# Two-layer hybrid network of recurrent, attention and Fourier mixers with feed-forward blocks

A Trainium2 kernel in Tile, and a series of changes to it. Each change is traced through the code, then its result is given.

The kernel keeps the residual stream `h` and its split copies `xh` and `xl` in SBUF, and runs projections whose weights `wunit` streams in and splits into high and low parts. In `mixer_even` generators interleave three kinds of work: projections, the recurrent heads of `hgrn_head`, and a 32-block attention pipeline that takes one head step and three `fill` steps per round. Inside `manual_schedule` the PE executes in the order in which the code emits its instructions, while the other engines may be reordered. Work buffers come from `self.t` with the slot counts in `TMP`, and the eight PSUM banks are divided into three `mm`, two `ps`, two `pa` and one `pc`. A tile that finds no free slot waits until every user of an earlier tile of its tag is done.

## The inputs

The reference program's inputs, by name, type and shape:

~~~text
x: float32 [1, 512, 1024]
ev_w_in: float32 [1, 1024, 3592]
ev_fox_bf: float32 [1, 8]
hgrn_lb: float32 [3, 512]
ev_hgrn_norm_g: float32 [1, 128]
ev_w_out: float32 [1, 1024, 1024]
od_w_in: float32 [1, 1024, 2560]
od_conv_w: float32 [1, 4, 512]
od_conv_b: float32 [1, 512]
od_gate_a_w: float32 [1, 8, 64, 64]
od_gate_a_b: float32 [1, 512]
od_gate_x_w: float32 [1, 8, 64, 64]
od_gate_x_b: float32 [1, 512]
od_lru_lambda: float32 [1, 512]
od_w_out: float32 [1, 1024, 1024]
ffn_w13: float32 [2, 1024, 5632]
ffn_w2: float32 [2, 2816, 1024]
ln_g: float32 [2, 2, 1024]
ln_b: float32 [2, 2, 1024]
p_2: float32 [2, 1, 512, 256]
positions_2: int32 [1, 512]
ffn1_norm_2: float32 [2, 1024]
ffn1_w_gate_2: float32 [2, 1024, 2816]
ffn1_w_up_2: float32 [2, 1024, 2816]
ffn1_w_down_2: float32 [2, 2816, 1024]
mix_norm_2: float32 [2, 1024]
w_in_2: float32 [2, 1024, 1744]
mla_q_norm_2: float32 [2, 384]
mla_w_uq_2: float32 [2, 384, 768]
mla_kv_norm_2: float32 [2, 256]
mla_w_ukv_2: float32 [2, 256, 1024]
mlstm_conv_w_2: float32 [2, 5, 256]
mlstm_conv_b_2: float32 [2, 256]
mlstm_w_q_2: float32 [2, 4, 64, 64]
mlstm_w_k_2: float32 [2, 4, 64, 64]
mlstm_i_bias_2: float32 [2, 2, 4]
mlstm_f_bias_2: float32 [2, 2, 4]
mlstm_head_norm_2: float32 [2, 256]
mlstm_skip_2: float32 [2, 256]
fnet_w_2: float32 [2, 4, 64, 64]
fnet_b_2: float32 [2, 256]
w_out_2: float32 [2, 1024, 1024]
ffn2_norm_2: float32 [2, 1024]
ffn2_w_gate_2: float32 [2, 1024, 2816]
ffn2_w_up_2: float32 [2, 1024, 2816]
ffn2_w_down_2: float32 [2, 2816, 1024]
ple_gate_norm_2: float32 [2, 1024]
ple_w_gate_2: float32 [2, 1024, 1024]
ple_w_proj_2: float32 [2, 256, 1024]
ple_post_norm_2: float32 [2, 1024]
final_norm_2: float32 [1024]
~~~

## The kernel

This version passes the check below. Parts that the changes do not touch are left out, as marked.

~~~python
from contextlib import ExitStack
from itertools import chain, repeat
import numpy as np
import concourse.bass as bass
import concourse.tile as tile
from concourse import mybir
from concourse._compat import with_exitstack
F32 = mybir.dt.float32
F32R = mybir.dt.float32r
BF16 = mybir.dt.bfloat16
U8 = mybir.dt.uint8
I32 = mybir.dt.int32
AF = mybir.ActivationFunctionType
ALU = mybir.AluOpType
AX = mybir.AxisListType
S = 512
D = 1024
FF = 2816
NF = FF // 128
NEG = -1e30
ALPHA = 4.0 ** 0.25
EPS1 = 1e-5
EPS2 = 1e-6
MAGIC = 12582912.0
LEVELS = (64, 32, 16, 8, 4, 2, 1)
TMP = {"fa": 2, "ft": 2, "fh": 2, "sq": 2, "sqa": 1, "rsa": 1, "rsrow": 2}
def _t_units(w, kts):
    k, m = w.shape
    a = w.reshape(k // 128, 128, m // 128, 128).transpose(2, 1, 0, 3)
    out = []
    for mt in range(m // 128):
        k0 = 0
        for n in kts:
            out.append(a[mt, :, k0:k0 + n, :].reshape(128, n * 128))
            k0 += n
    return out
def _v_units(w, per):
    k, n = w.shape
    a = w.reshape(k // 128, 128, n).transpose(1, 0, 2)
    return [a[:, i:i + per, :].reshape(128, per * n) for i in range(0, k // 128, per)]
def _cols(v):
    v = np.asarray(v)
    lead = int(np.prod(v.shape[:-1])) if v.ndim > 1 else 1
    return v.reshape(lead, v.shape[-1] // 128, 128).transpose(2, 0, 1).reshape(128, -1)
def _rows8(v):
    a = np.zeros((128, 1), v.dtype)
    a[: v.size, 0] = v.reshape(-1)
    return a
def _pair_blocks(w):
    n = w.shape[0]
    return w.reshape(n // 2, 2, 64, 64).transpose(1, 2, 0, 3).reshape(128, n // 2 * 64)
def pack_weights(x):
    units = {}
    def put(name, lst):
        for i, u in enumerate(lst):
            units[(name, i)] = u
    w = x["ev_w_in"][0]
    sec = [w[:, i * 512:(i + 1) * 512] for i in range(7)]
    for n, i in (("qa", 0), ("fa", 1), ("ga", 3), ("qb", 4), ("kb", 5)):
        put(n, _t_units(sec[i], (8,)))
    put("ia", _v_units(sec[2], 2))
    put("vb", _v_units(sec[6], 2))
    fb = w[:, 3584:3592].reshape(8, 128, 8).transpose(1, 0, 2).reshape(128, 64)
    put("fb", [fb])
# ... lines 65 to 68 left out
    for n, i in (("xr", 0), ("gr", 1), ("qd", 2), ("kd", 3)):
        put(n, _t_units(sec[i], (8,)))
    put("vd", _v_units(sec[4], 2))
    put("od_oa", _t_units(x["od_w_out"][0][:512], (4,)))
    put("od_ob", _t_units(x["od_w_out"][0][512:], (4,)))
# ... lines 74 to 133 left out
def pack_blocks(x):
    parts = {"ga": _pair_blocks(x["od_gate_a_w"][0]), "gx": _pair_blocks(x["od_gate_x_w"][0])}
    for i in range(2):
        parts[f"mq{i}"] = _pair_blocks(x["mlstm_w_q_2"][i])
        parts[f"mk{i}"] = _pair_blocks(x["mlstm_w_k_2"][i])
        parts[f"fw{i}"] = _pair_blocks(x["fnet_w_2"][i])
    where, off = {}, 0
    for k, a in parts.items():
        where[k] = (off, a.shape[1])
        off += a.shape[1]
    return where, np.ascontiguousarray(np.concatenate(list(parts.values()), axis=1))
def make_consts():
    p = np.arange(128)[:, None]
# ... lines 147 to 151 left out
    c["inv"] = np.tile(inv.astype(np.float32), 4)[:, None]
    c["sgn"] = np.where((p % 64) < 32, -1.0, 1.0)
    c["fox"] = np.where(f > p, NEG, 0.0)
    for m in LEVELS:
        blk = (p // (2 * m)) == (f // (2 * m))
        c[f"L{m}"] = blk & ((p // m) % 2 == 0) & ((f // m) % 2 == 1)
# ... lines 158 to 171 left out
    for k, a in c.items():
        where[k] = (off, a.shape[1])
        off += a.shape[1]
    arr = np.concatenate([np.asarray(a, np.float32) for a in c.values()], axis=1)
    s = np.arange(512)
    ang = 2.0 * np.pi * ((s[:, None] * s[None, :]) % 512) / 512.0
# ... lines 178 to 180 left out
    alt = np.tile(np.where(np.arange(257) % 2 == 0, sc, -sc), (128, 1))
    dft = np.concatenate([dft, alt], axis=1)
    return where, np.ascontiguousarray(arr), np.ascontiguousarray(dft.astype(np.float32))
class K:
    def __init__(self, ctx, tc, aps, wwhere, swhere, bwhere, cwhere, debug=None):
# ... lines 186 to 188 left out
        E = ctx.enter_context
        P = lambda name, bufs: E(tc.tile_pool(name=name, bufs=bufs))
# ... lines 191 to 195 left out
        self.mm = E(tc.tile_pool(name="mm", bufs=3, space=bass.MemoryType.PSUM))
        self.pss = E(tc.tile_pool(name="ps", bufs=2, space=bass.MemoryType.PSUM))
        self.pa = E(tc.tile_pool(name="pa", bufs=2, space=bass.MemoryType.PSUM))
        self.pc = E(tc.tile_pool(name="pc", bufs=1, space=bass.MemoryType.PSUM))
    def sc(self, name, i=0, n=1):
        o, _ = self.sw[name]
        return self.smalls[:, o + i:o + i + n]
    def cn(self, name):
        return self.cts[name]
    def load_consts(self, pool, names):
        o = self.cw[names[0]][0]
        n = sum(self.cw[k][1] for k in names)
        t = self.t("rsrow")[:, :n] if pool is None else pool.tile([128, n], F32, name="c_" + names[0])
        self.nc.gpsimd.dma_start(t, self.aps["consts"][:, o:o + n])
        for k in names:
            a, m = self.cw[k]
            self.cts[k] = t[:, a - o:a - o + m]
        return t
    def as_bf16(self, pool, name):
        src = self.cn(name)
        t = pool.tile([128, src.shape[-1]], BF16, name="b_" + name)
        self.nc.vector.tensor_copy(t, src)
        return t
    def acc(self):
        return self.mm.tile([128, S], F32, tag="mm", name="mm")
    def ps(self, which):
        if which == "m":
            return self.acc()
        pool = {"s": self.pss, "a": self.pa, "c": self.pc}[which]
        return pool.tile([128, S], F32, tag="p" + which, name="p" + which)
    def t(self, tag):
        return self.tmp.tile([128, S], F32, tag=tag, name=tag, bufs=TMP[tag])
    def tap(self, name, ap):
        if self.debug is not None and name in self.debug:
            self.nc.sync.dma_start(self.debug[name], ap)
    def setup(self):
        nc, tc = self.nc, self.tc
        xT = self.aps["x"]
        self.h = [self.res.tile([128, S], F32, name=f"h{i}") for i in range(8)]
        self.xh = [self.res.tile([128, S], F32R, name=f"xh{i}") for i in range(8)]
        self.xl = [self.res.tile([128, S], F32R, name=f"xl{i}") for i in range(8)]
# ... lines 237 to 239 left out
        self.smalls = self.const.tile([128, n], F32, name="smalls")
        nc.scalar.dma_start(self.smalls, self.aps["smalls"])
        self.cts = {}
        self.load_consts(self.const, ["ident", "selneg", "inv", "sgn"])
        for i in range(8):
            self.split(self.h[i], self.xh[i], self.xl[i])
        self.ident = self.cn("ident")
        self.ones = self.const.tile([128, 128], F32, name="ones")
        nc.vector.memset(self.ones, 1.0)
        self.onesD = self.const.tile([128, 128], F32, name="onesD")
        nc.vector.memset(self.onesD, 1.0 / D)
        self.identb = self.const.tile([128, 128], BF16, name="identb")
        nc.vector.tensor_copy(self.identb, self.ident)
        self.selb = self.const.tile([128, 8], BF16, name="selb")
        nc.vector.tensor_copy(self.selb, self.cn("selneg"))
    def split(self, src, hi, lo, scale=None):
        nc = self.nc
        if scale is None:
            nc.scalar.copy(hi, src)
            nc.vector.tensor_tensor(lo, src, hi.bitcast(F32), op=ALU.subtract)
        else:
            nc.scalar.activation(hi, src, AF.Copy, scale=scale)
            nc.vector.scalar_tensor_tensor(lo, src, scale, hi.bitcast(F32), op0=ALU.mult, op1=ALU.subtract)
    def stack(self, w, src, tag, dup, scale=None):
        nc = self.nc
        st = [w.tile([128, S], F32R, name=f"{tag}{e}", bufs=2) for e in range(2)]
        lo = w.tile([128, S], F32R, name=f"{tag}l", bufs=2) if dup else self.t("fh").bitcast(F32R)
        for e in range(2):
            r = slice(64 * e, 64 * e + 64)
            if scale is None:
                nc.scalar.copy(st[e][r], src[r])
            else:
                nc.scalar.activation(st[e][r], src[r], AF.Copy, scale=scale)
        for e in range(2):
            r = slice(64 * e, 64 * e + 64)
            if scale is None:
                nc.vector.tensor_tensor(lo[r], src[r], st[e][r].bitcast(F32), op=ALU.subtract)
            else:
# ... lines 278 to 282 left out
    def wunit(self, name, i):
        off, n = self.ww[(name, i)]
        raw = self.wraw.tile([128, 1024], F32, tag="raw", name="raw")
        self.nc.sync.dma_start(raw[:, :n], self.aps["w"][off:off + 128 * n].rearrange("(p n) -> p n", p=128))
        hi = self.whl.tile([128, 1024], F32R, tag="whi", name="whi")
        lo = self.whl.tile([128, 1024], F32R, tag="wlo", name="wlo")
        self.nc.scalar.copy(hi[:, :n], raw[:, :n])
        self.nc.vector.tensor_tensor(lo[:, :n], raw[:, :n], hi[:, :n].bitcast(F32), op=ALU.subtract)
        return hi, lo
# ... lines 292 to 324 left out
    def finish(steps):
        while True:
            try:
                next(steps)
            except StopIteration as e:
                return e.value
    def gemm(self, *a, **k):
        return self.finish(self.gemm_steps(*a, **k))
    def gemm_v(self, *a, **k):
        return self.finish(self.gemm_v_steps(*a, **k))
    def stack_steps(self, w, name, i, tag, dup, scale=None):
        ps = yield from self.gemm_steps(name, ((i, 8),), self.xs)
        return self.stack(w, ps, tag, dup, scale)
    def rsqrt(self, dst, v, y, tmp):
        nc = self.nc
        nc.scalar.activation(y, v, AF.Abs_reciprocal_sqrt)
        nc.vector.tensor_tensor(tmp, y, y, op=ALU.mult)
        nc.vector.scalar_tensor_tensor(tmp, tmp, -0.5, v, op0=ALU.mult, op1=ALU.mult)
        nc.vector.scalar_tensor_tensor(dst, tmp, 1.5, y, op0=ALU.add, op1=ALU.mult)
    def rows_from_sq(self, parts, denom, eps):
        nc = self.nc
        ps = self.ps("c")
        ones = self.onesD if denom == D else self.ones
        for i, q in enumerate(parts):
            nc.tensor.matmul(ps, ones, q, start=(i == 0), stop=(i == len(parts) - 1))
        v = self.t("rsa")
        nc.vector.tensor_scalar(v, ps, 1.0 if denom == D else 1.0 / denom, eps, op0=ALU.mult, op1=ALU.add)
        r = self.t("rsrow")
        self.rsqrt(r, v, self.t("sq"), self.t("sqa"))
        return r
# ... lines 355 to 366 left out
    def ln_begin(self, alpha=ALPHA):
        self.ln_alpha = alpha
        self.ln_s = self.t("ft")
        self.ln_q = self.t("sqa")
        self.ln_c = self.t("ft")
        return self.ln_take
# ... lines 373 to 395 left out
    def ln_square(self, m):
        nc = self.nc
        if m == 0:
            nc.scalar.activation(self.ln_q, self.h[m], AF.Square)
            return
        self.ln_last = self.t("sq")
        nc.scalar.activation(self.ln_last, self.h[m], AF.Square)
        if m < 7:
            nc.gpsimd.tensor_tensor(self.ln_q, self.ln_q, self.ln_last, op=ALU.add)
# ... lines 405 to 433 left out
    def rms_start(self, name, layer):
        for i in range(8):
            self.split(self.h[i], self.xh[i], self.xl[i], scale=self.sc(name, layer * 8 + i))
        return self.rows_from_sq(self.sumsq(self.h), D, EPS2)
    @property
    def xs(self):
        return list(zip(self.xh, self.xl))
    def ffn(self, names, rs, finish):
        nc, tc = self.nc, self.tc
        g, u, d = names
        with tc.tile_pool(name="ffn", bufs=1) as fp:
            hh = [fp.tile([128, S], F32R, name=f"hh{i}") for i in range(NF)]
            hl = [fp.tile([128, S], F32R, name=f"hl{i}") for i in range(NF)]
            for f in range(NF):
# ... lines 448 to 453 left out
                a = self.t("fa")
                if rs is not None:
                    t1 = self.t("ft")
                    nc.vector.tensor_tensor(t1, pg, rs, op=ALU.mult)
# ... lines 458 to 460 left out
                    a = b
                else:
                    nc.scalar.activation(a, pg, AF.Silu)
                hp = self.t("fh")
                nc.vector.tensor_tensor(hp, a, pu, op=ALU.mult)
                self.split(hp, hh[f], hl[f])
            if finish is None:
                finish = self.ln_begin()
            for m in range(8):
                ps = self.gemm(d, ((3 * m, 8), (3 * m + 1, 8), (3 * m + 2, 6)), list(zip(hh, hl)))
                finish(m, ps)
    def res_add(self, m, ps):
        self.nc.vector.tensor_tensor(self.h[m], self.h[m], ps, op=ALU.add)
    def res_half(self, m, ps):
        t = self.t("fh")
        self.nc.scalar.activation(t, ps, AF.Copy, scale=0.5)
        self.nc.vector.tensor_tensor(self.h[m], self.h[m], t, op=ALU.add)
    def lower_bounds(self, p, w):
        nc = self.nc
        lb3 = self.sc("lb", 0, 12).rearrange("p (r t) -> p r t", r=3)
        mx = w.tile([128, 4], F32, name="lbm")
        nc.vector.tensor_tensor(mx, lb3[:, 0, :], lb3[:, 1, :], op=ALU.max)
        nc.vector.tensor_tensor(mx, mx, lb3[:, 2, :], op=ALU.max)
        le = w.tile([128, 3, 4], F32, name="lbe")
# ... lines 485 to 487 left out
        sm = w.tile([128, 4], F32, name="lbs")
# ... lines 489 to 491 left out
        lb = p.tile([128, 4], F32, name="lb")
        nc.vector.tensor_tensor(lb, le[:, 0, :], sm, op=ALU.mult)
        lbc = p.tile([128, 4], F32, name="lbc")
# ... lines 495 to 497 left out
    def mixer_even(self):
        nc, tc = self.nc, self.tc
        with ExitStack() as st:
            p = st.enter_context(tc.tile_pool(name="even", bufs=1))
            w = st.enter_context(tc.tile_pool(name="evenw", bufs=2))
            yh, yl = self.xh, self.xl
            lmask = p.tile([128, len(LEVELS), 128], U8, name="lmask")
            names = ["fox"] + [f"L{m}" for m in LEVELS]
            self.load_consts(None, names[:4])
            self.load_consts(None, names[4:])
            foxb = self.as_bf16(p, "fox")
            for i, m in enumerate(LEVELS):
                nc.vector.tensor_copy(lmask[:, i, :], self.cn(f"L{m}"))
            reset = p.tile([128, S], F32, name="reset")
            nc.vector.memset(reset, 1.0)
            nc.vector.memset(reset.rearrange("p (c t) -> p c t", t=128)[:, :, 0:1], 0.0)
            lb, lbc = self.lower_bounds(p, w)
            kT = p.tile([128, 4, 512], F32, tag="kT", name="kT")
            lf = p.tile([128, 4, 512], F32, tag="lf", name="lf")
            for hd in range(4):
                ps = self.gemm("fa", ((hd, 8),), self.xs)
                k, l = kT[:, hd, :], lf[:, hd, :]
                nc.scalar.activation(l, ps, AF.Sigmoid)
                nc.scalar.activation(k, ps, AF.Sigmoid, scale=-1.0)
                nc.vector.tensor_scalar(k, k, lbc[:, hd:hd + 1], None, op0=ALU.mult)
                nc.vector.tensor_scalar(l, l, lbc[:, hd:hd + 1], lb[:, hd:hd + 1], op0=ALU.mult, op1=ALU.add)
# ... lines 524 to 526 left out
            for hd in range(4):
                ps = self.gemm("qa", ((hd, 8),), self.xs)
                q = p.tile([128, S], F32, name=f"qT{hd}")
                nc.scalar.copy(q, ps)
                qT.append(q)
            with tc.manual_schedule(engines={mybir.EngineType.PE}):
                va = p.tile([128, 4, 512], F32, name="va")
                vb = p.tile([128, 4, 512], F32, name="vb")
                c3 = p.tile([128, S], BF16, name="c3")
                yb = [p.tile([128, S], F32, name=f"yb{pr}") for pr in range(4)]
                prep = {}
                def values(name, v):
                    ps = yield from self.gemm_v_steps(name, 4, 2, 512, self.xs)
                    for tb in range(4):
                        nc.scalar.copy(v[:, tb, :], ps[tb])
                def decay():
                    psf = yield from self.gemm_steps("fb", ((0, 8),), self.xs, m=8)
                    self.fox_decay(c3, psf)
                def pair(pr):
                    q = yield from self.stack_steps(w, "qb", pr, "aq", True, scale=0.125)
                    k = yield from self.stack_steps(w, "kb", pr, "ak", False)
                    prep[pr] = q, k
                def heads(hds, banks):
                    for hd in hds:
                        yield from self.hgrn_head(w, hd, qT[hd], kT[:, hd, :], lf[:, hd, :], va, reset, lmask, banks)
                def gate(hd):
                    ps = yield from self.gemm_steps("ga", ((hd, 8),), self.xs)
                    g = self.t("fa")
                    nc.scalar.activation(g, ps, AF.Silu)
                    o = qT[hd]
                    sq = self.t("sq")
                    nc.scalar.activation(sq, o, AF.Square)
                    r = self.rows_from_sq([sq], 128, EPS1)
                    nc.vector.scalar_tensor_tensor(o, o, self.sc("hng"), r, op0=ALU.mult, op1=ALU.mult)
                    nc.vector.tensor_tensor(o, o, g, op=ALU.mult)
                    self.tap(f"ya{hd}", o)
                def first_out():
                    for hd in range(4):
                        self.split(qT[hd], yh[hd], yl[hd])
                    for m in range(8):
                        ps = yield from self.gemm_steps("ev_oa", ((m, 4),), self.xs[:4])
                        nc.vector.scalar_tensor_tensor(self.h[m], self.h[m], ALPHA, ps, op0=ALU.mult, op1=ALU.add)
                        yield
                hs = heads((0, 1), ("s", "a"))
                for n, _ in enumerate(chain(values("ia", va), decay(), pair(0), values("vb", vb))):
                    if n % 4 == 3:
                        next(hs, None)
                for _ in hs:
                    pass
                hs = heads((2, 3), ("m", "c"))
                fill = chain(pair(1), gate(0), pair(2), gate(1), pair(3), gate(2), gate(3), repeat(None, 18), first_out())
                self.pipeline(self.fox_steps(w, prep, vb, c3, foxb, yb), 32, 2, hs, fill, 3)
                for _ in fill:
                    pass
            for pr in range(4):
                self.split(yb[pr], yh[4 + pr], yl[4 + pr])
            take = self.ln_begin(1.0)
            for m in range(8):
                take(m, self.gemm("ev_ob", ((m, 4),), self.xs[4:]))
    def qk(self, sp, qs, ql, ks, r0, b):
        nc = self.nc
        n = max(256, (b + 1) * 128)
        sl = slice(b * 128, (b + 1) * 128)
        nc.tensor.matmul(sp[:, :n], qs[:, sl], ks[:, :n], start=True, stop=False)
        nc.tensor.matmul(sp[:, :n], ql[r0:r0 + 64, sl], ks[r0:r0 + 64, :n], start=False, stop=False)
    def softmax_rows(self, w, sp, n, scale):
        nc = self.nc
        mx = w.tile([128, 1], F32, name="smx", bufs=4)
        nc.vector.tensor_reduce(mx, sp[:, :n], axis=AX.X, op=ALU.max)
        nm = w.tile([128, 1], F32, name="snm", bufs=4)
        nc.vector.tensor_scalar(nm, mx, -scale, None, op0=ALU.mult)
        e = w.tile([128, S], F32, name="sme", bufs=3)
        sm = w.tile([128, 1], F32, name="ssm", bufs=4)
        nc.scalar.activation(e[:, :n], sp[:, :n], AF.Exp, bias=nm, scale=scale, accum_out=sm)
        rc = w.tile([128, 1], F32, name="src", bufs=4)
        nc.vector.reciprocal(rc, sm)
        nc.gpsimd.tensor_scalar(e[:, :n], e[:, :n], rc, None, op0=ALU.mult)
        return e
    def hgrn_head(self, w, hd, q, k, lf, va, reset, lmask, banks):
        nc = self.nc
        b = lf
        nc.vector.tensor_tensor_scan(b, reset, lf, 0.0, op0=ALU.mult, op1=ALU.add)
        ST = w.tile([128, S], F32, name="hg_st", bufs=1)
        sp = self.ps(banks[0])
        for c in range(4):
            sl = slice(c * 128, (c + 1) * 128)
            nc.tensor.matmul(sp[:, sl], k[:, sl], q[:, sl], start=True, stop=True)
        idm = self.ident.rearrange("p (o s) -> p o s", o=1).to_broadcast([128, 4, 128])
        nc.vector.tensor_tensor(ST.rearrange("p (c t) -> p c t", c=4), sp.rearrange("p (c t) -> p c t", c=4), idm, op=ALU.mult)
        for i, m in enumerate(LEVELS):
            nb = S // (2 * m)
            v4 = lambda x: x.rearrange("p (n e m) -> p n e m", e=2, m=m)
# ... lines 619 to 625 left out
            nc.vector.tensor_tensor(v4(x)[:, :, 1, :], v4(dl)[:, :, 1, :], v4(q)[:, :, 1, :], op=ALU.mult)
            yield
            sp = self.ps(banks[0])
            for c in range(4):
                sl = slice(c * 128, (c + 1) * 128)
                nc.tensor.matmul(sp[:, sl], x[:, sl], x[:, sl], start=True, stop=True)
            mk = lmask[:, i:i + 1, :].to_broadcast([128, 4, 128])
            nc.vector.copy_predicated(ST.rearrange("p (c t) -> p c t", c=4), mk, sp.rearrange("p (c t) -> p c t", c=4))
        eb = w.tile([128, S], F32, name="hg_eb", bufs=1)
        nc.scalar.activation(eb, b, AF.Exp)
        qd = self.t("ft")
        nc.vector.tensor_tensor(qd, q, eb, op=ALU.mult)
        b3 = b.rearrange("p (c t) -> p c t", t=128)
        kd = self.t("fh")
        nc.vector.tensor_tensor(kd.rearrange("p (c t) -> p c t", t=128), b3, b3[:, :, 127:128].to_broadcast([128, 4, 128]), op=ALU.subtract)
        nc.scalar.activation(kd, kd, AF.Exp, scale=-1.0)
        nc.gpsimd.tensor_tensor(kd, kd, k, op=ALU.mult)
        yield
        tp = self.ps(banks[1])
        for c in range(3):
            nc.tensor.transpose(tp[:, c * 128:(c + 1) * 128], kd[:, c * 128:(c + 1) * 128], self.ident)
        kt = w.tile([128, 384], F32, name="hg_kt", bufs=1)
        nc.scalar.copy(kt, tp[:, :384])
        yield
        up = self.ps(banks[1])
        for c in range(3):
            nc.tensor.matmul(up[:, c * 128:(c + 1) * 128], kt[:, c * 128:(c + 1) * 128], va[:, c, hd * 128:(hd + 1) * 128], start=True, stop=True)
        st = w.tile([128, 3, 128], F32, name="hg_S", bufs=1)
        nc.vector.tensor_copy(st[:, 0, :], up[:, 0:128])
        for c in (1, 2):
            nc.vector.scalar_tensor_tensor(st[:, c, :], st[:, c - 1, :], eb[:, c * 128 + 127:c * 128 + 128], up[:, c * 128:(c + 1) * 128], op0=ALU.mult, op1=ALU.add)
        yield
        o = self.ps(banks[1])
        for c in range(4):
            sl = slice(c * 128, (c + 1) * 128)
            nc.tensor.matmul(o[:, sl], va[:, c, hd * 128:(hd + 1) * 128], ST[:, sl], start=True, stop=(c == 0))
            if c:
                nc.tensor.matmul(o[:, sl], st[:, c - 1, :], qd[:, sl], start=False, stop=True)
        nc.vector.tensor_copy(q, o)
        yield
    def log_sigmoid_rows(self, z, x, bias, rows):
        nc = self.nc
        nc.vector.tensor_scalar(z, x, bias, None, op0=ALU.add)
        l = self.t("fa")[:rows]
        nc.scalar.activation(l, z, AF.Abs)
        nc.scalar.activation(l, l, AF.Exp, scale=-1.0)
        nc.scalar.activation(l, l, AF.Ln, bias=1.0)
        nc.vector.scalar_tensor_tensor(z, z, 0.0, l, op0=ALU.min, op1=ALU.subtract)
    def fox_decay(self, c3, psf):
        nc = self.nc
# ... lines 676 to 687 left out
    @staticmethod
    def pipeline(steps, n, lead, side, fill, per):
        first, second, third = steps
        for j in range(n + lead + 1):
            if j < n:
                first(j, fill)
            next(side, None)
            for _ in range(per):
                next(fill, None)
            if 0 <= j - lead < n:
                second(j - lead)
            if 0 <= j - lead - 1 < n:
                third(j - lead - 1)
    def fox_steps(self, w, prep, vb, c3, foxb, yb):
        nc = self.nc
        live = {}
        def first(j, fill):
            pr, e, b = j // 8, j // 4 % 2, j % 4
            while pr not in prep:
                next(fill)
            (qs, ql), (ks, _) = prep[pr]
            n = (b + 1) * 128
            sp = self.ps("s")
            self.qk(sp, qs[e], ql, ks[e], 64 * e, b)
            hd = 2 * pr + e
            nc.tensor.matmul(sp[:, :n], self.selb[0:96, hd:hd + 1].to_broadcast([96, 128]), c3[0:96, :n], start=False, stop=False)
            nc.tensor.matmul(sp[:, b * 128:n], self.identb, foxb, start=False, stop=True)
            live[j] = self.softmax_rows(w, sp, n, 1.0)
        def second(j):
            b = j % 4
            live[j] = self.transposed(w, live[j], b + 1)
        def third(j):
            pr, e, b = j // 8, j // 4 % 2, j % 4
            self.weighted(yb[pr], vb, 2 * pr + e, e, b, live.pop(j))
            if j % 8 == 7:
                self.tap(f"yb{pr}", yb[pr])
        return first, second, third
    def transposed(self, w, x, n):
        nc = self.nc
        tp = self.ps("a")
        for k in range(n):
            nc.tensor.transpose(tp[:, k * 128:(k + 1) * 128], x[:, k * 128:(k + 1) * 128], self.ident)
        pt = w.tile([128, S], F32, name="apt", bufs=2)
        nc.scalar.copy(pt[:, :n * 128], tp[:, :n * 128])
        return pt
    def weighted(self, y, v, hd, e, b, pt):
        nc = self.nc
        o = self.ps("a")
        r, sl = slice(64 * e, 64 * e + 64), slice(b * 128, (b + 1) * 128)
        for k in range(b + 1):
            nc.tensor.matmul(o[r, 0:128], v[:, k, hd * 64:(hd + 1) * 64], pt[:, k * 128:(k + 1) * 128], start=(k == 0), stop=(k == b))
        nc.vector.tensor_copy(y[r, sl], o[r, 0:128])
    def block_diag(self, pool, name, nt):
        nc = self.nc
        t = pool.tile([128, nt, 128], F32, name=f"bd_{name}")
        nc.gpsimd.memset(t, 0.0)
        o, n = self.bw[name]
        src = self.aps["blocks"]
        for e in range(2):
            nc.sync.dma_start(t[64 * e:64 * e + 64, :, 64 * e:64 * e + 64], src[64 * e:64 * e + 64, o:o + n].rearrange("p (t j) -> p t j", j=64))
        return t
    def mixer_odd(self):
        nc, tc = self.nc, self.tc
        with ExitStack() as st:
            p = st.enter_context(tc.tile_pool(name="odd", bufs=1))
            w = st.enter_context(tc.tile_pool(name="oddw", bufs=2))
# ... lines 754 to 759 left out
            e = w.tile([128, 4], F32, name="l_e")
            nc.scalar.activation(e, lam, AF.Abs)
            nc.scalar.activation(e, e, AF.Exp, scale=-1.0)
            y = w.tile([128, 4], F32, name="l_y")
# ... lines 764 to 766 left out
            y2 = w.tile([128, 4], F32, name="l_y2")
            nc.vector.tensor_tensor(y2, y, y, op=ALU.mult)
            s = w.tile([128, 4], F32, name="l_s")
# ... lines 770 to 775 left out
            sp = w.tile([128, 4], F32, name="l_sp")
            nc.vector.tensor_scalar(sp, lam, -1.0, 0.0, op0=ALU.mult, op1=ALU.max)
            nc.vector.tensor_tensor(sp, sp, s, op=ALU.add)
            c8p = p.tile([128, 4], F32, name="c8p")
            nc.vector.tensor_scalar(c8p, sp, 8.0, None, op0=ALU.mult)
            c8n = p.tile([128, 4], F32, name="c8n")
            nc.vector.tensor_scalar(c8n, sp, -8.0, None, op0=ALU.mult)
            xc4 = p.tile([128, 4, S], F32, tag="xc4", name="xc4")
            i4 = p.tile([128, 4, S], F32, tag="i4", name="i4")
# ... lines 785 to 795 left out
            for t in range(4):
                for bd, bias, lst in ((bda, "gab", r_), (bdx, "gxb", i_)):
                    ps = self.ps("s")
                    nc.tensor.matmul(ps, bd[:, t, :], xc[t], start=True, stop=True)
                    o = i4[:, t, :] if lst is i_ else p.tile([128, S], F32, name=f"lg_{bias}{t}")
# ... lines 801 to 803 left out
            for t in range(4):
                a = p.tile([128, S], F32, name=f"la{t}")
# ... lines 806 to 819 left out
            vd = p.tile([128, 4, 512], F32, name="vd")
            ps = self.gemm_v("vd", 4, 2, 512, self.xs)
            for tb in range(4):
                nc.scalar.copy(vd[:, tb, :], ps[tb])
            yd = []
            for pr in range(4):
                qs, ql = self.stack(w, self.gemm("qd", ((pr, 8),), self.xs), "aq", True, scale=0.125)
                ks, _ = self.stack(w, self.gemm("kd", ((pr, 8),), self.xs), "ak", False)
                o = self.ps("c")
                for e in range(2):
                    hd = 2 * pr + e
                    r0 = 64 * e
                    pt = p.tile([128, 4, 512], F32, tag=("xc4", "i4")[e], name="spt")
                    for b in range(4):
                        n = (b + 1) * 128
                        sp = self.ps("s")
                        self.qk(sp, qs[e], ql, ks[e], r0, b)
                        nc.tensor.matmul(sp[:, b * 128:n], self.identb, sbb, start=False, stop=True)
                        sg = w.tile([128, S], F32, name="sb_g")
                        nc.scalar.activation(sg[:, :n], sp[:, :n], AF.Sigmoid)
                        sn = w.tile([128, S], F32, name="sb_n")
                        nc.scalar.activation(sn[:, :n], sp[:, :n], AF.Sigmoid, scale=-1.0)
                        pr_ = w.tile([128, S + 1], F32, name="sb_p")
                        nc.gpsimd.memset(pr_[:, n:n + 1], 1.0)
                        nc.vector.tensor_tensor_scan(pr_[:, 0:n][:, ::-1], sn[:, 0:n][:, ::-1], sn[:, 0:n][:, ::-1], 1.0, op0=ALU.mult, op1=ALU.min)
                        nc.vector.tensor_tensor(sg[:, :n], sg[:, :n], pr_[:, 1:n + 1], op=ALU.mult)
                        tp = self.ps("a")
                        for kk in range(b + 1):
                            nc.tensor.transpose(tp[:, kk * 128:(kk + 1) * 128], sg[:, kk * 128:(kk + 1) * 128], self.ident)
                        nc.scalar.copy(pt[:, 0:b + 1, b * 128:n], tp[:, :n].rearrange("p (k q) -> p k q", q=128))
                    for kk in range(4):
                        nc.tensor.matmul(o[r0:r0 + 64, kk * 128:], vd[:, kk, hd * 64:(hd + 1) * 64], pt[:, kk, kk * 128:], start=(kk == 0), stop=(kk == 3))
                yd.append(p.tile([128, S], F32, name=f"yd{pr}"))
                nc.vector.tensor_copy(yd[pr], o)
                self.tap(f"yd{pr}", yd[pr])
            for t in range(4):
                ps = self.gemm("gr", ((t, 8),), self.xs)
                g = self.t("fa")
                nc.scalar.activation(g, ps, AF.Gelu_apprx_tanh)
                nc.vector.tensor_tensor(a_[t], g, a_[t], op=ALU.mult)
                self.tap(f"yc{t}", a_[t])
            for t in range(4):
                self.split(a_[t], yh[t], yl[t])
            for m in range(8):
                ps = self.gemm("od_oa", ((m, 4),), self.xs[:4])
                nc.vector.scalar_tensor_tensor(self.h[m], self.h[m], ALPHA, ps, op0=ALU.mult, op1=ALU.add)
            for pr in range(4):
                self.split(yd[pr], yh[4 + pr], yl[4 + pr])
            take = self.ln_begin(1.0)
            for m in range(8):
                take(m, self.gemm("od_ob", ((m, 4),), self.xs[4:]))
    def rope_tables(self):
        nc, tc = self.nc, self.tc
        t0, t1 = self.t("rsrow"), self.t("rsrow")
        a, f, t, q = (t0[:, k * 128:(k + 1) * 128] for k in range(4))
        pi_ = t1[:, 0:128].bitcast(I32)
        for g in range(4):
            nc.gpsimd.dma_start(pi_[32 * g:32 * g + 32, :], self.aps["pos"][:, g * 128:(g + 1) * 128].to_broadcast([32, 128]))
        nc.gpsimd.tensor_copy(a, pi_)
        nc.gpsimd.tensor_scalar(a, a, self.cn("inv"), None, op0=ALU.mult)
        nc.gpsimd.memset(f, 0.0)
        def wrap(x):
            nc.gpsimd.tensor_scalar(t, x, MAGIC, None, op0=ALU.add)
            nc.gpsimd.tensor_scalar(t, t, -MAGIC, None, op0=ALU.add)
            nc.gpsimd.tensor_tensor(x, x, t, op=ALU.subtract)
        def add_scaled(x, y, c):
            nc.gpsimd.tensor_scalar(t, y, c, None, op0=ALU.mult)
            nc.gpsimd.tensor_tensor(x, x, t, op=ALU.add)
        for e in (24, 16, 8, 0):
            turn = _turns(e)
            chi = float(np.round(turn * 65536.0) / 65536.0)
            clo = float(np.float32(turn - chi))
            nc.gpsimd.tensor_scalar(q, a, float(2.0 ** -e), MAGIC, op0=ALU.mult, op1=ALU.add)
            nc.gpsimd.tensor_scalar(q, q, -MAGIC, None, op0=ALU.add)
            add_scaled(a, q, -float(2 ** e))
            add_scaled(f, q, clo)
            nc.gpsimd.tensor_scalar(q, q, chi, None, op0=ALU.mult)
            wrap(q)
            nc.gpsimd.tensor_tensor(f, f, q, op=ALU.add)
            wrap(f)
        add_scaled(f, a, float(1.0 / (2.0 * np.pi)))
        wrap(f)
        nc.gpsimd.tensor_scalar(a, f, 0.25, None, op0=ALU.add)
        wrap(a)
        for src, dst in ((f, self.sinT), (a, self.cosT)):
            for r in range(4):
                for g in range(4):
                    nc.gpsimd.tensor_copy(dst[32 * r:32 * r + 32, g * 128:(g + 1) * 128], src[32 * g:32 * g + 32, :])
    def rope_sines(self):
        nc = self.nc
        two_pi = 6.283185
        for dst in (self.sinT, self.cosT):
            nc.scalar.activation(dst, dst, AF.Sin, scale=two_pi)
        nc.gpsimd.tensor_scalar(self.sinT, self.sinT, self.cn("sgn"), None, op0=ALU.mult)
    def rope(self, dst, x, swapped):
        nc = self.nc
        t = self.t("fa")
        nc.vector.tensor_tensor(t, swapped, self.sinT, op=ALU.mult)
        nc.vector.tensor_tensor(dst, x, self.cosT, op=ALU.mult)
        nc.vector.tensor_tensor(dst, dst, t, op=ALU.add)
    def conv5(self, x, i, t, c):
        nc = self.nc
        col = lambda j: self.sc("mlstm_conv_w", (i * 5 + j) * 2 + t)
        nc.vector.tensor_scalar(c, x, col(2), None, op0=ALU.mult)
        for j in (0, 1, 3, 4):
            d = j - 2
            o, s = (slice(0, S - d), slice(d, S)) if d > 0 else (slice(-d, S), slice(0, S + d))
            nc.vector.scalar_tensor_tensor(c[:, o], x[:, s], col(j), c[:, o], op0=ALU.mult, op1=ALU.add)
    def mixer2(self, i):
        nc, tc = self.nc, self.tc
        with ExitStack() as st:
            p = st.enter_context(tc.tile_pool(name="m2", bufs=1))
            xh, xl = self.xh, self.xl
            self.load_consts(p, ["mf", "mb", "permd", "dup", "perm", "c64", "s64"])
            self.identr = p.tile([128, 128], F32R, name="identr")
            nc.vector.tensor_copy(self.identr, self.ident)
            mfb = [self.as_bf16(p, k) for k in ("mf", "mb")]
            rs = self.rms_start("mix_norm", i)
            def proj(name, k, tag):
                ps = self.gemm(name, ((k, 8),), self.xs)
                t = p.tile([128, S], F32, name=tag)
                nc.vector.tensor_tensor(t, ps, rs, op=ALU.mult)
                return t
# ... lines 943 to 949 left out
            rst = p.tile([128, 4], F32, name="rst")
            nc.scalar.copy(rst, tp.rearrange("p (t c) -> p t c", t=4)[:, :, 0])
            mvf = p.tile([128, 4, 324], F32, name="mv")
# ... lines 953 to 959 left out
            xc = [p.tile([128, S], F32, name=f"mxc{t}") for t in range(2)]
            with tc.tile_pool(name="mla", bufs=1, side="right") as mp:
                with tc.tile_pool(name="mlstm", bufs=1) as sp:
# ... lines 963 to 966 left out
                with tc.tile_pool(name="fnet", bufs=1) as fp:
# ... lines 968 to 974 left out
    def mlstm_gates(self, pool, i, krx):
        nc = self.nc
        gcol = pool.tile([128, 4, 4, 8], F32, name="gcol")
        em = pool.tile([128, 4, 2, 4], F32, name="em")
        R_ = [[pool.tile([128, S], F32R, name=f"g_R{k}{d}") for k in "hl"] for d in range(2)]
        with self.tc.tile_pool(name="gates", bufs=1) as p:
            lf = p.tile([8, S], F32, name="glf")
# ... lines 982 to 984 left out
            for d in range(2):
# ... lines 986 to 990 left out
                fl = p.tile([8, S], F32, name=f"g_f{d}")
# ... lines 992 to 994 left out
                G = p.tile([8, S], F32, name=f"g_G{d}")
                last = 127 - edge
                carry = None
                for b in (0, 1, 2, 3) if d == 0 else (3, 2, 1, 0):
# ... lines 999 to 1001 left out
                    carry = p.tile([8, 1], F32, name="g_c", bufs=8)
# ... lines 1003 to 1005 left out
                R = self.t("sq")
                nc.gpsimd.memset(R, 0.0)
                tot = fl.rearrange("p (c t) -> p c t", t=128)[:, :, last:last + 1]
                for s in range(4):
                    run = None
                    for tb in range(s, 4) if d == 0 else range(s, -1, -1):
# ... lines 1012 to 1015 left out
                        else:
                            nc.vector.tensor_scalar(R[32 * s:32 * s + 8, sl], G[:, sl], -1.0, run, op0=ALU.mult, op1=ALU.add)
                            if tb not in (0, 3):
                                nr = p.tile([8, 1], F32, name="g_r", bufs=8)
# ... lines 1020 to 1029 left out
    def mlstm_maps(self, p, i, mx, xc):
# ... lines 1031 to 1037 left out
        for t in range(2):
# ... lines 1039 to 1043 left out
            k = p.tile([128, S], F32, name=f"mk{t}")
# ... lines 1045 to 1047 left out
    def mlstm_heads(self, p, i, qT, kT, mv, xc, mfb, gcols, rows, mo):
        nc = self.nc
        gcol, em = gcols
        hm = p.tile([128, 4, 4, 64], F32, name="hm")
        for t in range(2):
            nc.scalar.activation(mo[t], mo[t], AF.Sigmoid)
        with self.tc.tile_pool(name="mheads", bufs=1) as w:
            for h in range(4):
                r0 = 64 * (h % 2)
                A = [[None] * 4, [None] * 4]
                for s in range(4):
                    sp = self.ps("s")
                    nc.tensor.matmul(sp, kT[h // 2][r0:r0 + 64, s * 128:(s + 1) * 128], qT[h // 2][r0:r0 + 64, :], start=True, stop=True)
                    for d in range(2):
# ... lines 1062 to 1071 left out
                        a = w.tile([128, hi - lo], F32, name=f"m_a{d}{s}")
                        nc.vector.tensor_tensor(a, e[:, lo:hi], sp[:, lo:hi], op=ALU.mult)
                        A[d][s] = (a, lo)
                for d in range(2):
# ... lines 1076 to 1082 left out
                    den = w.tile([128, 4, 1], F32, name="den", bufs=4)
# ... lines 1084 to 1095 left out
    def mlstm_finish(self, w, i, t, hm, xc, mo):
# ... lines 1097 to 1100 left out
        v, v1, v2 = (w.tile([128, 8], F32, name=f"hv{k}", bufs=2) for k in range(3))
# ... lines 1102 to 1115 left out
    def mla_maps(self, cp, p, i, krx, cq, ckv):
        nc = self.nc
        def normed(tiles, name, dim, k0):
            n = len(tiles)
            r = self.rows_from_sq(self.sumsq(tiles), dim, EPS2)
            for k, x in enumerate(tiles):
                nc.vector.scalar_tensor_tensor(x, x, self.sc(name, i * n + k), r, op0=ALU.mult, op1=ALU.mult)
                self.split(x, self.xh[k0 + k], self.xl[k0 + k])
            return self.xs[k0:k0 + n]
# ... lines 1125 to 1130 left out
        kr = p.tile([128, S], F32, name="kr")
        self.rope(kr, kd, ks)
        qn, qr, kn = [], [], []
        for h in range(4):
            ps = self.gemm(f"uqn{i}", ((h, 3),), xq)
            t = cp.tile([128, S], F32, tag=f"c{h}", name=f"qn{h}")
            nc.scalar.copy(t, ps)
            qn.append(t)
        for k in range(2):
# ... lines 1140 to 1144 left out
            q = cp.tile([128, S], F32, tag="c4", name="qr0") if k == 0 else p.tile([128, S], F32, name="qr1")
            self.rope(q, t, sw)
            qr.append(q)
        for h in range(4):
            ps = self.gemm(f"ukn{i}", ((h, 2),), xk)
            t = p.tile([128, S], F32, name=f"kn{h}")
            nc.vector.tensor_copy(t, ps)
            kn.append(t)
        v = p.tile([128, 4, 512], F32, name="mlav")
# ... lines 1154 to 1157 left out
    def mla(self, p, i, qn, qr, kn, kr, v):
        nc, tc = self.nc, self.tc
        scale = 192.0 ** -0.5
        with tc.tile_pool(name="mlaw", bufs=2, side="right") as w:
            for h in range(4):
                r0 = 64 * (h % 2)
                pt = w.tile([128, 4, 512], F32, name="mpt", bufs=1)
# ... lines 1165 to 1181 left out
    def fnet(self, p, i, fin):
# ... lines 1183 to 1185 left out
        dft = p.tile([128, 1281], F32, name="dft")
        nc.sync.dma_start(dft, self.aps["dft"])
        tab, alt = dft[:, :1024].rearrange("p (b s) -> p b s", b=2), dft[:, 1024:]
        for t in range(2):
# ... lines 1190 to 1201 left out
            abs_ = p.tile([128, 4, 128], F32, name="f_ab", bufs=2)
            nc.scalar.copy(abs_, ab.rearrange("p (k c) -> p k c", c=128))
            m = p.tile([128, 1], F32, name="f_m", bufs=2)
# ... lines 1205 to 1222 left out
    def ple(self, i):
        nc, tc = self.nc, self.tc
        with tc.tile_pool(name="ple", bufs=1) as p:
            ph, pl = [], []
            for k in range(2):
                x = p.tile([128, S], F32, name=f"p{k}")
                nc.sync.dma_start(x, self.aps["p"][i, k * 128:(k + 1) * 128, :])
                a = p.tile([128, S], F32R, name=f"ph{k}")
                b = p.tile([128, S], F32R, name=f"pl{k}")
# ... lines 1232 to 1235 left out
            for m in range(8):
                ps = self.gemm(f"plep{i}", ((m, 2),), list(zip(ph, pl)))
                t = p.tile([128, S], F32, name=f"e{m}")
# ... lines 1239 to 1251 left out
    def final(self, out):
        nc = self.nc
        r = self.rows_from_sq(self.sumsq(self.h), D, EPS2)
        for i in range(8):
            y = self.t("fa")
            nc.vector.scalar_tensor_tensor(y, self.h[i], self.sc("fin_norm", i), r, op0=ALU.mult, op1=ALU.mult)
            nc.sync.dma_start(out[i * 128:(i + 1) * 128, :], y)
    def taph(self, name):
        if self.debug is not None and name in self.debug:
            for i in range(8):
                self.nc.sync.dma_start(self.debug[name][i * 128:(i + 1) * 128, :], self.h[i])
    def run(self, out, stages=99):
        self.setup()
        for l in range(2):
            (self.mixer_even, self.mixer_odd)[l]()
            self.taph(f"mix{l}")
            if l == 1:
                tab = self.ctx.enter_context(self.tc.tile_pool(name="rope", bufs=1))
                self.cosT = tab.tile([128, S], F32, name="cosT")
                self.sinT = tab.tile([128, S], F32, name="sinT")
# ... lines 1272 to 1288 left out
def _turns(e):
    from fractions import Fraction
    two_pi = Fraction(6283185307179586476925286766559005768394338798750, 10 ** 48)
    t = Fraction(2 ** e) / (two_pi / 10)
    t = t / 10
    return float(t - round(t))
# ... lines 1295 to 1316 left out
def kernel_body(ctx, tc, aps, wheres, out, debug=None):
    k = K(ctx, tc, aps, *wheres, debug=debug)
    k.run(out)
def kernel(**inputs):
# ... lines 1321 to 1325 left out
    for n, a in arrays.items():
        feeds[f"in_{n}"] = a
        aps[n] = nc.dram_tensor(f"in_{n}", a.shape, mybir.dt.from_np(a.dtype), kind="ExternalInput").ap()
    out = nc.dram_tensor("out_0", (D, S), F32, kind="ExternalOutput").ap()
# ... lines 1330 to 1334 left out
~~~

## The check

Each version is built for the chip and then run in the instruction-level simulator with its race detector on. The run must end, and the outputs must be finite and agree with the reference within bounds. A version can fail by a data race (a PSUM bank conflict among them), a semaphore race, a deadlock, NaN or inf, wrong values, a read of memory that it has not written, or a refusal by the build. The simulator fills memory that was never written with NaN and refuses most reads of bytes that still belong to an earlier tile. Tile gives a tile its slot at its first write; tiles of one tag take their slots in the order in which the code first writes them, while other ready work may be reordered; a deadlock over slots is found when the kernel is built.

## Change 1, to the kernel above

~~~diff
--- before.py
+++ after.py
@@ -1,5 +1,5 @@
 from contextlib import ExitStack
-from itertools import chain, repeat
+from itertools import chain
 import numpy as np
 import concourse.bass as bass
 import concourse.tile as tile
@@ -205,7 +205,7 @@
     def load_consts(self, pool, names):
         o = self.cw[names[0]][0]
         n = sum(self.cw[k][1] for k in names)
-        t = self.t("rsrow")[:, :n] if pool is None else pool.tile([128, n], F32, name="c_" + names[0])
+        t = pool.tile([128, n], F32, name="c_" + names[0])
         self.nc.gpsimd.dma_start(t, self.aps["consts"][:, o:o + n])
         for k in names:
             a, m = self.cw[k]
@@ -502,12 +502,11 @@
             w = st.enter_context(tc.tile_pool(name="evenw", bufs=2))
             yh, yl = self.xh, self.xl
             lmask = p.tile([128, len(LEVELS), 128], U8, name="lmask")
-            names = ["fox"] + [f"L{m}" for m in LEVELS]
-            self.load_consts(None, names[:4])
-            self.load_consts(None, names[4:])
-            foxb = self.as_bf16(p, "fox")
-            for i, m in enumerate(LEVELS):
-                nc.vector.tensor_copy(lmask[:, i, :], self.cn(f"L{m}"))
+            with tc.tile_pool(name="evc", bufs=1) as cp:
+                self.load_consts(cp, ["fox"] + [f"L{m}" for m in LEVELS])
+                foxb = self.as_bf16(p, "fox")
+                for i, m in enumerate(LEVELS):
+                    nc.vector.tensor_copy(lmask[:, i, :], self.cn(f"L{m}"))
             reset = p.tile([128, S], F32, name="reset")
             nc.vector.memset(reset, 1.0)
             nc.vector.memset(reset.rearrange("p (c t) -> p c t", t=128)[:, :, 0:1], 0.0)
@@ -568,13 +567,13 @@
                         nc.vector.scalar_tensor_tensor(self.h[m], self.h[m], ALPHA, ps, op0=ALU.mult, op1=ALU.add)
                         yield
                 hs = heads((0, 1), ("s", "a"))
-                for n, _ in enumerate(chain(values("ia", va), decay(), pair(0), values("vb", vb))):
+                for n, _ in enumerate(chain(values("ia", va), decay(), values("vb", vb), pair(0))):
                     if n % 4 == 3:
                         next(hs, None)
                 for _ in hs:
                     pass
                 hs = heads((2, 3), ("m", "c"))
-                fill = chain(pair(1), gate(0), pair(2), gate(1), pair(3), gate(2), gate(3), repeat(None, 18), first_out())
+                fill = chain(pair(1), gate(0), pair(2), gate(1), pair(3), gate(2), gate(3), first_out())
                 self.pipeline(self.fox_steps(w, prep, vb, c3, foxb, yb), 32, 2, hs, fill, 3)
                 for _ in fill:
                     pass
@@ -606,7 +605,7 @@
         nc = self.nc
         b = lf
         nc.vector.tensor_tensor_scan(b, reset, lf, 0.0, op0=ALU.mult, op1=ALU.add)
-        ST = w.tile([128, S], F32, name="hg_st", bufs=1)
+        ST = self.t("rsa")
         sp = self.ps(banks[0])
         for c in range(4):
             sl = slice(c * 128, (c + 1) * 128)
@@ -631,7 +630,8 @@
                 nc.tensor.matmul(sp[:, sl], x[:, sl], x[:, sl], start=True, stop=True)
             mk = lmask[:, i:i + 1, :].to_broadcast([128, 4, 128])
             nc.vector.copy_predicated(ST.rearrange("p (c t) -> p c t", c=4), mk, sp.rearrange("p (c t) -> p c t", c=4))
-        eb = w.tile([128, S], F32, name="hg_eb", bufs=1)
+        yield
+        eb = self.t("sqa")
         nc.scalar.activation(eb, b, AF.Exp)
         qd = self.t("ft")
         nc.vector.tensor_tensor(qd, q, eb, op=ALU.mult)
@@ -640,7 +640,6 @@
         nc.vector.tensor_tensor(kd.rearrange("p (c t) -> p c t", t=128), b3, b3[:, :, 127:128].to_broadcast([128, 4, 128]), op=ALU.subtract)
         nc.scalar.activation(kd, kd, AF.Exp, scale=-1.0)
         nc.gpsimd.tensor_tensor(kd, kd, k, op=ALU.mult)
-        yield
         tp = self.ps(banks[1])
         for c in range(3):
             nc.tensor.transpose(tp[:, c * 128:(c + 1) * 128], kd[:, c * 128:(c + 1) * 128], self.ident)
~~~

The change loads the mask constants into a scoped `evc` pool, emits `values("vb", vb)` before `pair(0)`, drops the `repeat` padding, moves `ST` to `rsa` and `eb` to `sqa`, and relocates one `yield`. Two things are to be checked: whether `eb`'s `sqa` slot is freed without waiting on a `gate`, and whether `ST`'s single `rsa` slot is freed by work not queued behind `rows_from_sq`.

`eb` takes the only `sqa` slot (`"sqa": 1`), and `rsqrt` puts its `tmp` in the same one. Slots go in code order, so an `eb` that the code writes after a gate waits for that gate's `tmp`. That `tmp` needs only `y` and `v`, so this turn depends on whether `v` gets its buffer.

`v` is `self.t("rsa")`, and `"rsa": 1`. `ST` now holds that slot from a head's first step to the `o` matmuls of its eleventh. Heads 2 and 3 run beside `fill`, where `gate(0)` follows `pair(1)` and precedes the `pair(2)` that `first(16)` demands, while head 2 has its `tp` at j = 8 and head 3 ends at j = 21. The body of `gemm_steps` is not printed; take the `rows_from_sq` of `gate(0)` to fall ahead of head 2's `tp`, with `ST` live. A later gate beside a live `ST` meets `up`, `o` or head 3's `tp` in the same way.

The gate's matmul fills the single `pc` bank. `tensor_scalar` into `v` would empty it, but waits for `rsa`. Head 2 has `banks[1]` equal to `"c"`, so its `tp` transposes wait for that bank. PE order is fixed: the `o` matmuls stand behind `tp`, `ST` is never released, and `v` never gets its slot. The circle is closed.

Verdict: it deadlocks.

Result: the version deadlocked.

~~~text
DeadlockException: Deadlock detected!
Tile rsa_1497 (needed by I-1498, InstTensorScalarPtr from kernel.py::351) is waiting for a slot of tag 'rsa' (without tag= or offset=, a tile's tag is its name) of pool 'tmp' (bufs=1); all of that tag's slots are held by rsa_1133.
Tile whi_1899 (needed by I-1901, InstTensorCopy from kernel.py::289) is waiting for a slot of tag 'whi' (without tag= or offset=, a tile's tag is its name) of pool 'whl' (bufs=3); all of that tag's slots are held by whi_1511, whi_1621, whi_1737.
Tile raw_2382 (needed by I-2383, InstDMACopy from kernel.py::286) is waiting for a slot of tag 'raw' (without tag= or offset=, a tile's tag is its name) of pool 'wraw' (bufs=4); all of that tag's slots are held by raw_1897, raw_2011, raw_2122, raw_2274.
[cut]
~~~

## Change 2, to the kernel above

~~~diff
--- before.py
+++ after.py
@@ -574,7 +574,7 @@
                 for _ in hs:
                     pass
                 hs = heads((2, 3), ("m", "c"))
-                fill = chain(pair(1), gate(0), pair(2), gate(1), pair(3), gate(2), gate(3), repeat(None, 18), first_out())
+                fill = chain(pair(1), gate(0), pair(2), gate(1), pair(3), gate(2), gate(3), first_out())
                 self.pipeline(self.fox_steps(w, prep, vb, c3, foxb, yb), 32, 2, hs, fill, 3)
                 for _ in fill:
                     pass
~~~

The change removes the eighteen empty steps from `fill`, so that `first_out()` follows `gate(3)` directly. Two things are to be checked: whether heads 2 and 3 and their gates have written their final `qT` values before `first_out` splits them, and whether every projection that reads `self.xs` is emitted before `first_out` overwrites `yh` and `yl`.

`repeat(None, 18)` stood behind `gate(3)`, so every step up to the end of `gate(3)` keeps its place beside the head steps. A head has eleven printed yields, so head 3 makes its last write, `nc.vector.tensor_copy(q, o)`, in round j = 21, and each gate reads its `qT` at the same point as in the passing kernel. `chain` exhausts `gate(3)`, whose last write is `nc.vector.tensor_tensor(o, o, g, op=ALU.mult)`, before `first_out` emits its first `split`. All four `qT` tiles are final there.

After `fa` and `qa`, the projections that read the old `self.xs` are `ia`, `fb`, `vb` and `pair(0)`, drained by the earlier loop, then three pairs and four gates in `fill`. All precede `first_out`. The attention steps read `prep`, `vb`, `c3` and `foxb`. The overwrite of `yh[0]` to `yh[3]` waits for matmuls earlier in PE order, and the `ev_oa` matmuls follow it. They move eighteen `fill` steps earlier, and their `ps` is emptied by the DVE update of `h[m]`, so no wait points forward.

Verdict: it passes the check.

Result: the version passed the check.

## Change 3, to the kernel above

~~~diff
--- before.py
+++ after.py
@@ -568,7 +568,7 @@
                         nc.vector.scalar_tensor_tensor(self.h[m], self.h[m], ALPHA, ps, op0=ALU.mult, op1=ALU.add)
                         yield
                 hs = heads((0, 1), ("s", "a"))
-                for n, _ in enumerate(chain(values("ia", va), decay(), pair(0), values("vb", vb))):
+                for n, _ in enumerate(chain(values("ia", va), decay(), values("vb", vb), pair(0))):
                     if n % 4 == 3:
                         next(hs, None)
                 for _ in hs:
~~~

The change emits `values("vb", vb)` before `pair(0)` in the chain that runs beside heads 0 and 1. Two things are to be checked: whether the PSUM banks and `fh` slots that the reordered steps and the heads hold are always released by work earlier in the PE order, and whether `va`, `vb`, `c3` and `prep[0]` are all written before their first readers.

Heads 0 and 1 run one after the other on banks `"s"` and `"a"`, two slots each. Each bank is emptied by ACT or DVE code written right behind its matmuls: the `idm` multiply, `copy_predicated`, `nc.scalar.copy(kt, tp[:, :384])`, the `st` updates, `nc.vector.tensor_copy(q, o)`. The reordered projections end in `nc.scalar.copy(v[:, tb, :], ps[tb])` or in `stack`. `fh` has two slots. A head's `kd` keeps one until its transposes, one head step later. `pair(0)` takes one for the `lo` of `kb`; `stack` has no yield, and `first` discards that tile as `_`. Both fit at once, and neither is held by work behind the waiter.

`values("ia", va)` and `decay()` still lead the chain, so head steps drawn during them keep their places, and any later `up` finds `va` written. Outside the steps that write them, `vb`, `c3` and `prep[0]` have their first readers in `weighted` and `first`, reached through `self.pipeline`. The `for` loop drains the whole chain before that call, in either order of its last two members, so every reader follows its writer.

Verdict: it passes the check.

Result: the version passed the check.

## Change 4, to the kernel above

~~~diff
--- before.py
+++ after.py
@@ -631,7 +631,8 @@
                 nc.tensor.matmul(sp[:, sl], x[:, sl], x[:, sl], start=True, stop=True)
             mk = lmask[:, i:i + 1, :].to_broadcast([128, 4, 128])
             nc.vector.copy_predicated(ST.rearrange("p (c t) -> p c t", c=4), mk, sp.rearrange("p (c t) -> p c t", c=4))
-        eb = w.tile([128, S], F32, name="hg_eb", bufs=1)
+        yield
+        eb = self.t("sqa")
         nc.scalar.activation(eb, b, AF.Exp)
         qd = self.t("ft")
         nc.vector.tensor_tensor(qd, q, eb, op=ALU.mult)
~~~

The change moves `eb` from its own `hg_eb` buffer to the shared `sqa` tag and adds a `yield` before it, so each head takes one step more. Two things are to be checked: whether `eb` and the `rows_from_sq` scratch can share the one `sqa` slot without a cyclic wait, and whether each head writes its `qT` before the matching `gate` reads it.

`eb` and the `tmp` of `rsqrt` take the one `sqa` slot in code order. With a gate first, `tmp` hangs on `v`, whose `rsa` slot only `rows_from_sq` uses in `mixer_even`, and on a matmul earlier in PE order. With `eb` first, its last reader is the `st` update for `c` = 2, two yields later, behind `tp` and `up` in bank `"c"`. One gate in between fills that bank, but `v` empties it without `sqa`; `up` runs, `st` frees `eb`, `tmp` follows. Two gates would have to fit into six `fill` steps.

Heads 0 and 1 are drained before any gate. With twelve steps per head, head 2 ends at j = 11 and head 3 at j = 23, after 69 `fill` steps. `gate(3)` reads `qT[3]` after ten projections of one shape and y steps each, at step 10y + 1. The passing kernel ends head 3 after 63 steps, so y is at least 7, and 71 exceeds 69. `gate(2)` reads at step 64 or later, past 33. Extra draws in `first` until then stop at `pair(2)`, five projections short. Gates are seven or more steps apart.

Verdict: it passes the check.

Result: the version passed the check.
